# A change to a kernel

A Trainium2 kernel in Tile. Each change is traced through the code before it is run; then its result is given, and at the end why.

## The inputs

From the reference program:

~~~python
D_MODEL = 2048
BATCH = 1
SEQ = 512
DEPTH = 1
ATTN_WIDTH = D_MODEL // 2
ATTN_HEAD_DIM = 128
ATTN_HEADS = ATTN_WIDTH // ATTN_HEAD_DIM
DILATED_BRANCHES = ((128, 1), (512, 4), (2048, 16))
ROPE_THETA = 500000.0
ROPE_DIM = ATTN_HEAD_DIM // 4
HG_WIDTH = D_MODEL - ATTN_WIDTH
HG_EXPAND = 128
HG_HEADS = HG_WIDTH // HG_EXPAND
HG_CHUNK = 64
MIX_WIDTH = ATTN_WIDTH + HG_WIDTH
IN_COLS = 3 * ATTN_WIDTH + 4 * HG_WIDTH
D_FF = 4 * D_MODEL
N_MOD = 6
EPS = 1e-6
kernel_name = 'hybrid_dilated_attn_hgrn2_block'
_drawn_inputs = setup_inputs
def setup_inputs(seed: int = 0) -> dict:
    key = jax.random.key(seed)
    ks = jax.random.split(key, 20)
    f32 = jnp.float32
    nrm = lambda k, shape, scale: jax.random.normal(k, shape, f32) * scale
    gain = lambda k, shape: 1.0 + 0.05 * jax.random.normal(k, shape, f32)
    x = jax.random.normal(ks[0], (BATCH, SEQ, D_MODEL), f32)
    c = jax.random.normal(ks[1], (BATCH, D_MODEL), f32)
    positions = (jnp.arange(SEQ, dtype=jnp.int32)[None, :]
                 + jax.random.randint(ks[2], (BATCH, 1), 0, 4096, dtype=jnp.int32))
    return {
        'x': x,
        'c': c,
        'positions': positions,
        'norm1_w': gain(ks[3], (DEPTH, D_MODEL)),
        'w_ada': nrm(ks[4], (DEPTH, D_MODEL, N_MOD * D_MODEL), 0.5 * D_MODEL ** -0.5),
        'b_ada': nrm(ks[5], (DEPTH, N_MOD * D_MODEL), 0.02),
        'w_in': nrm(ks[6], (DEPTH, D_MODEL, IN_COLS), D_MODEL ** -0.5),
        'q_norm_w': gain(ks[7], (DEPTH, ATTN_HEAD_DIM)),
        'k_norm_w': gain(ks[8], (DEPTH, ATTN_HEAD_DIM)),
        'attn_out_norm_w': gain(ks[9], (DEPTH, ATTN_WIDTH)),
        'hg_lb_logits': nrm(ks[10], (DEPTH + 1, HG_WIDTH), 0.5),
        'hg_norm_w': gain(ks[11], (DEPTH, HG_EXPAND)),
        'w_out': nrm(ks[12], (DEPTH, MIX_WIDTH, D_MODEL), MIX_WIDTH ** -0.5),
        'norm2_w': gain(ks[13], (DEPTH, D_MODEL)),
        'w_ff1': nrm(ks[14], (DEPTH, D_MODEL, D_FF), D_MODEL ** -0.5),
        'w_ff2': nrm(ks[15], (DEPTH, D_FF, D_MODEL), D_FF ** -0.5),
    }
def setup_inputs(seed=0):
    import zlib
    import numpy as np
    out = dict(_drawn_inputs(seed))
    spreads = {}
    factors = {'norm1_w': 4.863,
     'q_norm_w': 8.0,
     'k_norm_w': 8.0,
     'attn_out_norm_w': 31.162,
     'hg_lb_logits': 7.483,
     'hg_norm_w': 7.366,
     'norm2_w': 8.0}
    for name, (base, spread) in spreads.items():
        noise = np.random.default_rng([zlib.crc32(name.encode()), seed]).standard_normal(out[name].shape)
        drawn = base * np.exp(spread * noise) if base else spread * noise
        out[name] = __import__('jax').numpy.asarray(drawn.astype(out[name].dtype))
    for name, factor in factors.items():
        out[name] = (out[name] * factor).astype(out[name].dtype)
    return out
~~~

## The kernel

This version passes the check below. Parts that the changes do not touch are left out, as marked.

~~~python
from contextlib import ExitStack
import concourse.bass as bass
import concourse.tile as tile
from concourse import mybir
from concourse._compat import with_exitstack
from concourse.masks import make_identity
F32 = mybir.dt.float32
F32R = mybir.dt.float32r
I32 = mybir.dt.int32
AF = mybir.ActivationFunctionType
ALU = mybir.AluOpType
AX = mybir.AxisListType
P = 128
D = 2048
S = 512
NK = D // P
NT = S // P
AH = 8
HH = 8
DH = 128
FF = 4 * D
EPS = 1e-6
MAGIC = 12582912.0
# ... lines 24 to 27 left out
NLEV = 6
QS = float(DH) ** -0.5
def _split(nc, pool, src, n=512, eng=None):
    hi = pool.tile([P, 512], F32R, name="whi", tag="whi")[:, 0:n]
    lo = pool.tile([P, 512], F32R, name="wlo", tag="wlo")[:, 0:n]
    nc.scalar.copy(hi, src)
    (eng or nc.vector).tensor_tensor(lo, src, hi.bitcast(F32), op=ALU.subtract)
    return hi, lo
@with_exitstack
def hybrid_block(ctx, tc, x, c, positions, norm1_w, w_ada, b_ada, w_in, q_norm_w, k_norm_w,
                 attn_out_norm_w, hg_lb_logits, hg_norm_w, w_out, norm2_w, w_ff1, w_ff2,
                 lnc, hgmask, inv_freq, out):
    nc = tc.nc
    pe, dve, act, pool = nc.tensor, nc.vector, nc.scalar, nc.gpsimd
    x_t = x[0].rearrange("(t p) d -> p t d", p=P)
    o_t = out[0].rearrange("(t p) d -> p t d", p=P)
# ... lines 44 to 48 left out
    const = ctx.enter_context(tc.tile_pool(name="const", bufs=1))
    pw = ctx.enter_context(ExitStack())
    wr = pw.enter_context(tc.tile_pool(name="wr", bufs=4))
    pa = ctx.enter_context(ExitStack())
    ca = pa.enter_context(tc.tile_pool(name="ca", bufs=1))
    dr = ctx.enter_context(tc.tile_pool(name="dr", bufs=1, space=bass.MemoryType.DRAM))
    ps = ctx.enter_context(tc.tile_pool(name="ps", bufs=4, space=bass.MemoryType.PSUM))
    def bank(name, tag="bg"):
        return ps.tile([P, 512], F32, name=name, tag=tag)
    ident = const.tile([P, P], F32, name="ident")
    make_identity(nc, ident)
    mhalf = const.tile([P, 32], F32, name="mhalf")
    pool.memset(mhalf, -0.5)
    crow = ca.tile([P, P], F32, name="crow", tag="rows")
    nc.sync.dma_start(crow[0:NK], c[0].rearrange("(r p) -> r p", p=P))
    nc.sync.dma_start(crow[NK:2 * NK], norm1_w[0].rearrange("(r p) -> r p", p=P))
    nc.sync.dma_start(crow[2 * NK:P], b_ada[0].rearrange("(r p) -> r p", p=P))
    ps_c = bank("ps_c")
    pe.transpose(ps_c[:, 0:P], crow, ident)
    n1c = const.tile([P, NK], F32, name="n1c")
    dve.tensor_copy(n1c, ps_c[:, NK:2 * NK])
    bcol = const.tile([P, 96], F32, name="bcol")
    dve.tensor_copy(bcol, ps_c[:, 2 * NK:P])
    sc = const.tile([P, NK], F32, name="sc")
    sig_ready = act.activation(sc, ps_c[:, 0:NK], AF.Sigmoid)
    sc_ready = dve.tensor_tensor(sc, ps_c[:, 0:NK], sc, op=ALU.mult)
    rows = ca.tile([P, P], F32, name="rows", tag="rows")
    pool.memset(rows, 0.0)
    posi = ca.tile([NT, P], I32, name="posi")
    pool.dma_start(rows[0:16], norm2_w[0].rearrange("(r p) -> r p", p=P))
    pool.dma_start(rows[16:24], attn_out_norm_w[0].rearrange("(r p) -> r p", p=P))
    pool.dma_start(rows[24:40], hg_lb_logits.rearrange("l (r p) -> (l r) p", p=P))
    pool.dma_start(rows[40:41], hg_norm_w)
    pool.dma_start(posi, positions[0].rearrange("(r p) -> r p", p=P))
    cols = const.tile([P, 48], F32, name="cols")
    n2c, aoc, hgc, posc = cols[:, 0:16], cols[:, 16:24], cols[:, 40:41], cols[:, 44:48]
    rw = ca.tile([P, 2, 32], F32, name="rw")
    wcol = ca.tile([P, 2], F32, name="wcol")
    for i, w in enumerate((q_norm_w, k_norm_w)):
        pool.dma_start(rw[:, i], w[:, 0:32].broadcast_to([P, 32]))
        pool.dma_start(wcol[:, i:i + 1], w.rearrange("o p -> p o"))
    pool.memset(wcol[0:32], 1.0)
    lnc_sb = ca.tile([P, 512], F32, name="lnc_sb")
    pool.dma_start(lnc_sb, lnc)
    hgm = ca.tile([P, NLEV, 32], F32, name="hgm")
    pool.dma_start(hgm, hgmask.rearrange("p (l t) -> p l t", t=32))
    ifq = ca.tile([P, 16], F32, name="ifq")
    pool.dma_start(ifq, inv_freq.broadcast_to([P, 16]))
    def gemv(view, vec, col0, n=512, early=False):
        accs = [(work("acc") if early else gv.tile([P, 512], F32, name="acc"))[:, 0:n] for _ in range(2)]
        nk = 512 // n
        for k0 in range(0, NK, nk):
            raw = spare.pop(0) if early and spare else slot("araw") if early else gv.tile([P, 512], F32, name="araw", bufs=4)
            raw = raw.rearrange("p (k n) -> p k n", n=n)
            nc.sync.dma_start(raw, view[:, k0:k0 + nk, col0:col0 + n])
            for k in range(k0, k0 + nk):
                acc = accs[k % 2]
                if k < 2:
                    dve.tensor_scalar(acc, raw[:, k - k0], vec[:, k:k + 1], None, op0=ALU.mult)
                else:
                    dve.scalar_tensor_tensor(acc, raw[:, k - k0], vec[:, k:k + 1], acc, op0=ALU.mult, op1=ALU.add)
            yield
        gemv.acc = accs
    def run_all(g):
        for _ in g:
            pass
        return gemv.acc
    def to_cols(accs, dst):
        nb = accs[0].shape[1] // P
        parts = 1 if nb == 4 else 2
        if parts == 1:
            dve.tensor_tensor(accs[0], accs[0], accs[1], op=ALU.add)
        yield
        pc = bank("pc")
        for j in range(nb):
            for u in range(parts):
                c = (j * parts + u) * P
                pe.transpose(pc[:, c:c + P], accs[u][:, j * P:(j + 1) * P], ident)
        for j in range(nb):
            c = pc[:, j * parts * P:(j + 1) * parts * P]
            act.activation(c, c, AF.Copy, accum_out=dst[:, j:j + 1])
    g1c = const.tile([P, NK], F32, name="g1c")
    s1c = const.tile([P, NK], F32, name="s1c")
    g2c = const.tile([P, NK], F32, name="g2c")
    s2c = const.tile([P, NK], F32, name="s2c")
    gcol = const.tile([P, NK], F32, name="gcol")
    def mod_cols(kind, b, dst, nw, n=512, early=False):
        for _ in gemv(ada_v, sc, kind * D + b * n, n, early):
            yield
        nb = n // P
        d = dst[:, b * nb:(b + 1) * nb]
        yield from to_cols(gemv.acc, d)
        dve.tensor_tensor(d, d, bcol[:, kind * NK + b * nb:kind * NK + (b + 1) * nb], op=ALU.add)
        if nw is not None:
            mod_cols.last = dve.scalar_tensor_tensor(d, d, 1.0, nw[:, b * nb:(b + 1) * nb], op0=ALU.add, op1=ALU.mult)
        yield
    def mod_rows(kind, dst):
        col = gcol
        for b in range(4):
            yield from mod_cols(kind, b, col, None)
        for _ in range(3):
            yield
        pr = bank("pr")
        pe.transpose(pr[0:NK, 0:P], col, ident)
        row = work("row")
        act.copy(row[0:NK, 0:P], pr[0:NK, 0:P])
        nc.sync.dma_start(dst.rearrange("o (r p) -> (o r) p", p=P), row[0:NK, 0:P])
        yield
    def load_w(view, k0, c0, n=512, eng=None, ahead=True, raws=None):
        with tc.high_priority() if ahead else ExitStack():
            raw = wr.tile([P, 2, n], F32, name="wraw", tag="raw", bufs=4)
            nc.sync.dma_start(raw, view[:, k0:k0 + 2, c0:c0 + n])
            if raws is not None:
                raws[:] = [raw[:, 0], raw[:, 1]]
            return [_split(nc, wr, raw[:, j], n, eng if j else None) for j in range(2)]
    def tok_mm(banks, hi, lo, whi, wlo, first, last):
        for ti in range(NT):
            ts = slice(ti * P, (ti + 1) * P)
            pe.matmul(banks[ti], lhsT=hi[:, ts], rhs=whi, start=first, stop=False)
            pe.matmul(banks[ti], lhsT=hi[:, ts], rhs=wlo, start=False, stop=False)
            pe.matmul(banks[ti], lhsT=lo[:, ts], rhs=whi, start=False, stop=last)
    def ch_mm(banks, hi, lo, whi, wlo, first, last):
        for j in range(len(banks)):
            js = slice(j * P, (j + 1) * P)
            pe.matmul(banks[j], lhsT=whi[:, js], rhs=hi, start=first, stop=False)
            pe.matmul(banks[j], lhsT=whi[:, js], rhs=lo, start=False, stop=False)
            pe.matmul(banks[j], lhsT=wlo[:, js], rhs=hi, start=False, stop=last)
    def rstd_of(dst, ss, n, inv_n):
        dve.tensor_scalar(dst, ss, inv_n, EPS, op0=ALU.mult, op1=ALU.add)
        pool.tensor_tensor(dst, dst, mhalf[:, 0:n], op=ALU.pow)
    io = pa.enter_context(tc.tile_pool(name="io", bufs=30))
    pk = ctx.enter_context(ExitStack())
    gv = pk.enter_context(tc.tile_pool(name="gv", bufs=2))
    wk = pk.enter_context(tc.tile_pool(name="wk", bufs=8))
    atp = pk.enter_context(tc.tile_pool(name="atp", bufs=1))
    sm = pk.enter_context(tc.tile_pool(name="sm", bufs=4))
    edge = ctx.enter_context(tc.tile_pool(name="edge", bufs=1, side="right"))
    edge.tile([P, 24], F32, name="edge_pad")
    ph1 = ctx.enter_context(ExitStack())
    ph0 = ctx.enter_context(ExitStack())
    hp1 = ph1.enter_context(tc.tile_pool(name="hp1", bufs=1, side="right"))
    hp0 = ph0.enter_context(tc.tile_pool(name="hp0", bufs=1, side="right"))
    def slot(name, dt=F32):
        return io.tile([P, 512], dt, name=name, tag="io")
    def work(name, dt=F32):
        return wk.tile([P, 512], dt, name=name, tag="wk")
    def pair(i):
        return [(hp0, hp1)[i % 2].tile([P, S], F32R, name=f"{c}{i}", tag=f"{c}{i}") for c in ("hi", "lo")]
    def split_to(hl, src):
        act.copy(hl[0], src)
        dve.tensor_tensor(hl[1], src, hl[0].bitcast(F32), op=ALU.subtract)
    for i in (*range(0, NK, 2), *range(1, NK, 2)):
        pair(i)
    hhi, hlo, spare = [], [], []
    first_scale = mod_cols(1, 0, g1c, n1c, 256, True)
    for _ in range(8):
        next(first_scale)
    xs = [[slot("xs") for _ in range(4)] for _ in range(NT)]
    ssx = sm.tile([P, NT, 4], F32, name="ssx", bufs=1)
    rx = sm.tile([P, NT], F32, name="rx", bufs=1)
# ... lines 209 to 211 left out
    for q in range(4):
        for ti in range(NT):
            jk = work("jk")
            with tc.issue_after(sc_ready.ins), tc.issue_after(sig_ready.ins):
                if q == 3 and ti % 2:
                    dve.tensor_tensor_reduce(jk, xs[ti][q], xs[ti][q], op0=ALU.mult, op1=ALU.add, scale=1.0, scalar=0.0,
                                             accum_out=ssx[:, ti, q:q + 1])
                else:
                    act.activation(jk, xs[ti][q], AF.Square, accum_out=ssx[:, ti, q:q + 1])
    dve.tensor_reduce(rx, ssx, axis=AX.X, op=ALU.add)
    rstd_of(rx, rx, NT, 1.0 / D)
    run_all(first_scale)
    second_scale = mod_cols(1, 1, g1c, n1c, 256, True)
    spare.extend((hp0, hp1)[k % 2].tile([P, 512], F32, name="araw", tag=f"{c}{k}")
                 for k in range(8, NK) for c in ("hi", "lo"))
    for _ in range(8):
        next(second_scale)
    xnT = []
    for q in range(4):
# ... lines 231 to 235 left out
        for j in range(4):
            pt = bank("ptx")
            for ti in range(NT):
                pe.transpose(pt[:, ti * P:(ti + 1) * P], xs[ti][q][:, j * P:(j + 1) * P], ident)
            t = slot("xnT")
            act.copy(t, pt)
            xnT.append(t)
    def first_groups(c_f, c_q, before, after):
        bt = [bank("prj", tag="mm") for _ in range(4)]
        bc = [bank("prc") for _ in range(2)]
        for k0 in range(0, NK, 2):
            before(k0)
            wt = load_w(win_v, k0, c_f, ahead=False)
            wc = load_w(win_v, k0, c_q, 256, None, ahead=False)
            for j in range(2):
                k = k0 + j
# ... lines 252 to 255 left out
    def scale_block(k0):
        if k0 == 0:
            run_all(second_scale)
        elif k0 < 14:
            run_all(mod_cols(1, k0 // 2 + 1, g1c, n1c, 256, True))
        for k in (k0, k0 + 1):
            scaled(k)
    def shift_start(k0):
        if k0 == 14:
            for _ in range(12):
                bg_step()
    shift_done, behind = set(), []
    def shift_gen(b):
        yield from mod_cols(0, b, s1c, None, 512, True)
        shift_done.add(b)
    def shift_block(k0):
        behind.extend((k0, k0 + 1))
        for _ in range(8):
            bg_step()
        while k0 == NK - 2 and len(shift_done) < 4:
            bg_step()
        for k in [k for k in behind if k // 4 in shift_done]:
            shifted(k)
            behind.remove(k)
    def scaled(k):
        for l, t in zip((hhi, hlo), pair(k)):
            l.append(t)
        act.activation(xnT[k], xnT[k], AF.Copy, scale=g1c[:, k:k + 1])
        act.copy(hhi[k], xnT[k])
        dve.tensor_tensor(hlo[k], xnT[k], hhi[k].bitcast(F32), op=ALU.subtract)
    def shifted(k):
        act.activation(hhi[k], xnT[k], AF.Identity, bias=s1c[:, k:k + 1])
        act.activation(xnT[k], xnT[k], AF.Identity, bias=s1c[:, k:k + 1])
        dve.tensor_tensor(hlo[k], xnT[k], hhi[k].bitcast(F32), op=ALU.subtract)
    bgw = []
    def bg_step():
        while bgw:
            try:
                return next(bgw[0])
            except StopIteration:
                bgw.pop(0)
    tasks = []
    def tick(n=1):
        for _ in range(n):
            while tasks:
                try:
                    next(tasks[0])
                    break
                except StopIteration:
                    tasks.pop(0)
    owed = [0.0]
    def project(c0, mm, rate=1.85, after=None):
        banks = [bank("prj", tag="mm") for _ in range(4)]
        for k0 in range(0, NK, 2):
            for j, (whi, wlo) in enumerate(load_w(win_v, k0, c0, 512, None)):
                k = k0 + j
                mm(banks, hhi[k], hlo[k], whi, wlo, k == 0, k == NK - 1)
                tick()
                owed[0] += rate
# ... lines 315 to 323 left out
    def split_mix():
        if len(mixp) == NK or mix[korder[len(mixp)]] is None:
            return False
        mixp.append(pair(len(mixp)))
        split_to(mixp[-1], mix[korder[len(mixp) - 1]])
        return True
    def split_early(k):
        if k >= 8 and len(mixp) < k - 1:
            split_mix()
    def evac(banks, name):
        ts = []
        for ti in range(NT):
            t = slot(name)
            with tc.high_priority():
                act.copy(t, banks[ti])
            ts.append(t)
        return ts
    def qk_norm(ts, i, rs):
        for ti in range(NT):
            jk = wk.tile([P, 512], F32, name="jk", tag="ev", bufs=2)
            for h in range(4):
                hs = slice(h * DH, (h + 1) * DH)
                act.activation(jk[:, hs], ts[ti][:, hs], AF.Square, accum_out=rs[:, ti, h:h + 1])
            tv = ts[ti].rearrange("p (h d) -> p h d", d=DH)
            x1, x2 = tv[:, :, 0:16], tv[:, :, 16:32]
            r = sm.tile([P, 4, 4, 16], F32, name="rot", bufs=2)
# ... lines 350 to 365 left out
    def qk(c0, name, i):
        ts = evac(project(c0, tok_mm), name)
        rs = sm.tile([P, NT, 4], F32, name=f"rs{i}", bufs=2)
        bgw.insert(0, qk_norm(ts, i, rs))
        return ts if i else (ts, rs)
    def attention(qr, ks, vs):
        qs, rsq = qr
        place = {3: (0, 0), 2: (1, 0), 0: (1, 384), 1: (2, 0)}
        def heads_t(h):
            tT = []
            for i, src in enumerate((qs, ks)):
                pt = bank("ptq")
                for ti in range(NT):
                    pe.transpose(pt[:, ti * P:(ti + 1) * P], src[ti][:, h * DH:(h + 1) * DH], ident)
                t = work("qT")
                act.activation(t, pt, AF.Copy, scale=wcol[:, i:i + 1])
                tT.append(t)
            return tT
        def scores(h, qT, kT):
            lsum = sm.tile([P, NT], F32, name="lsum")
            m = sm.tile([P, NT], F32, name="m")
# ... lines 387 to 416 left out
        def values(h, p_sb, lsum):
            hs = slice(h * DH, (h + 1) * DH)
            po = bank("po")
            for ti in range(NT):
                b, o = place[ti]
                for sj in range(ti + 1):
                    pe.matmul(po[:, ti * P:(ti + 1) * P], lhsT=p_sb[b][:, o + sj * P:o + (sj + 1) * P],
                              rhs=vs[sj][:, hs], start=sj == 0, stop=sj == ti)
            dve.reciprocal(lsum, lsum)
            for ti in range(NT):
                dve.tensor_scalar(qs[ti][:, hs], po[:, ti * P:(ti + 1) * P], lsum[:, ti:ti + 1], None, op0=ALU.mult)
# ... lines 428 to 442 left out
    def attention_out(aos):
        ssa = sm.tile([P, NT, 2], F32, name="ssa", bufs=1)
        ra = sm.tile([P, NT], F32, name="ra", bufs=1)
        for ti in range(NT):
            for u in range(2):
                jk = wk.tile([P, 512], F32, name="jk", tag="ev", bufs=2)
# ... lines 449 to 459 left out
    def to_mix(k, src, hs, wcol):
        pt = bank("ptm")
        for ti in range(NT):
            pe.transpose(pt[:, ti * P:(ti + 1) * P], src[ti][:, hs], ident)
        mix[k] = slot("mix")
        act.activation(mix[k], pt, AF.Identity, scale=wcol)
    at_bufs = []
    def forget(hd, src, f, bias=0.0):
        act.activation(f, src, AF.Sigmoid, bias=bias)
        dve.tensor_scalar(f, f, omlb[:, hd:hd + 1], lb[:, hd:hd + 1], op0=ALU.mult, op1=ALU.add)
    def hgrn_q(ht):
# ... lines 471 to 477 left out
        for q in qs:
            sg = wk.tile([P, 512], F32, name="sg", tag="ev", bufs=2)
# ... lines 480 to 482 left out
        return qs
    def blocks32(dst, lhs, rhs):
        for b in range(16):
            r0 = (b % 4) * 32
            bs = slice(b * 32, b * 32 + 32)
            pe.matmul(dst[r0:r0 + 32, (b // 4) * 32:(b // 4) * 32 + 32], lhsT=lhs[:, bs], rhs=rhs[:, bs],
                      start=True, stop=True)
    def hgrn_head(h, f, q, vs, ss):
        hs = slice(h * DH, (h + 1) * DH)
        AT = at_bufs[h % 2]
        far_sb = atp.tile([P, 6, P], F32, name="far_sb")
# ... lines 494 to 496 left out
        near = sm.tile([P, 4, 32], F32, name="near", bufs=2)
        def level(L):
            with tc.high_priority(offset=400):
                return level_ops(L)
# ... lines 501 to 517 left out
        def masked(src, l0, nl):
            mt = work("mt")[:, 0:nl * P].rearrange("p (l b t) -> p l b t", l=nl, t=32)
            for l in range(nl):
                dve.tensor_tensor(mt[:, l], src[:, l], hgm[:, l0 + l:l0 + l + 1].broadcast_to([P, 4, 32]), op=ALU.mult)
            if nl == 4:
                dve.tensor_tensor(mt[:, 0:2], mt[:, 0:2], mt[:, 2:4], op=ALU.add)
            return mt
# ... lines 525 to 580 left out
        for i, at in enumerate(((0, 1), (2, 3), (0, 2), (0, 3), (1, 2), (1, 3))):
# ... lines 582 to 592 left out
    def hgrn(fs, qs, vs, rs):
        ss = sm.tile([P, 4, NT], F32, name="hss", bufs=2)
        for h in range(4):
            yield from hgrn_head(h, fs[h], qs[h], vs, ss)
        rstd_of(rs.rearrange("p t h -> p (t h)"), ss.rearrange("p t h -> p (t h)"), 16, 1.0 / DH)
    def hg_gate(ht):
# ... lines 599 to 605 left out
        for g in gs:
            sg = wk.tile([P, 512], F32, name="sg", tag="ev", bufs=2)
# ... lines 608 to 610 left out
        return gs
    def hg_out(ht, gs, os_, rs):
        for _ in range(3):
            yield
        for h in range(4):
            hs = slice(h * DH, (h + 1) * DH)
            for ti in range(NT):
                dve.scalar_tensor_tensor(gs[ti][:, hs], os_[h][:, ti * P:(ti + 1) * P], rs[:, h, ti:ti + 1],
                                         gs[ti][:, hs], op0=ALU.mult, op1=ALU.mult)
            yield
            to_mix(8 + ht * 4 + h, gs, hs, hgc)
# ... lines 622 to 624 left out
    gate1 = dr.tile([1, D], F32, name="gate1")
    gate2 = dr.tile([1, D], F32, name="gate2")
# ... lines 627 to 630 left out
    for i in range(2):
        at = ca.tile([P, 4, P], F32, name=f"AT{i}")
        pool.memset(at, 0.0)
        at_bufs.append(at)
    def keep(banks, name, scale=1.0):
        ts = []
        for b in banks:
            t = slot(name)
            act.activation(t, b, AF.Copy, scale=scale)
            ts.append(t)
        return ts
    def shift_through(col0):
        yield from gemv(win_v, s1c, col0, early=col0 < 4096 + 512)
        col = sm.tile([P, 8], F32, name="scol", bufs=2)
        yield from to_cols(gemv.acc, col[:, 0:4])
        for h in range(4):
            if col0 == 3072:
                dve.tensor_scalar(col[:, 4 + h:5 + h], col[:, h:h + 1], QS, None, op0=ALU.mult)
                sg = wk.tile([P, 512], F32, name="sg", tag="ev", bufs=2)
                act.activation(sg, hq0[h], AF.Sigmoid, scale=1.0 / QS, bias=col[:, h:h + 1])
                dve.scalar_tensor_tensor(hq0[h], hq0[h], col[:, 4 + h:5 + h], sg, op0=ALU.add, op1=ALU.mult)
            else:
# ... lines 653 to 659 left out
    with tc.issue_after(mod_cols.last.ins):
        posf = ca.tile([NT, P], F32, name="posf")
        dve.tensor_copy(posf, posi)
        ps_v = bank("ps_v")
        pe.transpose(ps_v[:, 0:P], rows, ident)
        pe.transpose(ps_v[:, P:P + NT], posf, ident[0:NT, 0:NT])
        dve.tensor_copy(cols[:, 0:41], ps_v[:, 0:41])
        dve.tensor_copy(posc, ps_v[:, P:P + NT])
        lbm = ca.tile([P, 8], F32, name="lbm")
        lbe = ca.tile([P, 16], F32, name="lbe")
        lb = ca.tile([P, 8], F32, name="lb")
        omlb = ca.tile([P, 8], F32, name="omlb")
# ... lines 672 to 680 left out
        rot_w = ca.tile([P, 2, 4, NT, 16], F32, name="rot_w")
# ... lines 682 to 709 left out
        for i in range(2):
            for j, (tab, h) in enumerate(((cosT, 0), (sinT, 1), (cosT, 1), (sinT, 0))):
                w = rw[:, i:i + 1, h * 16:(h + 1) * 16].broadcast_to([P, NT, 16])
                pool.tensor_tensor(rot_w[:, i, j], tab, w, op=ALU.mult)
    bt, bc = first_groups(4096 + 512, 3072 + 256, lambda k0: None, shift_block)
    f1 = keep(bt, "f")
    hq0 += keep(bc, "gq", QS)
    later.insert(0, shift_through(4096 + 512))
    ordered = ctx.enter_context(ExitStack())
    ordered.enter_context(tc.manual_schedule(engines={mybir.EngineType.PE}))
    hrs = [sm.tile([P, 4, NT], F32, name=f"hrs{i}", bufs=1) for i in range(2)]
# ... lines 721 to 743 left out
    def project_out(q, rate, after):
        banks = [bank("prj", tag="bg" if q % 2 and i < 2 else "mm") for i in range(4)]
        for i0 in range(0, NK, 2):
            for j, (whi, wlo) in enumerate(load_w(wout_v, korder[i0], q * 512)):
                i = i0 + j
                while q == 0 and len(mixp) <= i:
# ... lines 750 to 761 left out
    def nothing(i):
        pass
    banks = project_out(0, 0, nothing)
# ... lines 765 to 768 left out
    up = pw.enter_context(tc.tile_pool(name="up", bufs=1))
    xr = pw.enter_context(tc.tile_pool(name="xr", bufs=4))
    up_ = ctx.enter_context(ExitStack())
    gp = up_.enter_context(tc.tile_pool(name="gp", bufs=1))
    x1p = up_.enter_context(tc.tile_pool(name="x1p", bufs=1))
    gv = up_.enter_context(tc.tile_pool(name="gv2", bufs=2))
    wk = gv
    gate1_bc = gp.tile([P, D], F32, name="gate1_bc", tag="gate")
# ... lines 777 to 780 left out
    x1 = [[x1p.tile([P, 512], F32, name=f"x1_{ti}_{q}") for q in range(4)] for ti in range(NT)]
    x1d = dr.tile([S, D], F32, name="x1d").rearrange("(t p) d -> p t d", p=P)
    ss2 = const.tile([P, NT, 4], F32, name="ss2")
    r2 = const.tile([P, NT], F32, name="r2")
    uT = [up.tile([P, S], F32, name=f"u{k}") for k in range(NK)]
    h2 = [None] * NK
    def x1_transposed(q, tag):
        yield
        yield
        for j in range(4):
            k = q * 4 + j
            pt = bank("pt2", tag=tag)
            for ti in range(NT):
                pe.transpose(pt[:, ti * P:(ti + 1) * P], x1[ti][q][:, j * P:(j + 1) * P], ident)
            act.activation(uT[k], pt, AF.Copy, scale=g2c[:, k:k + 1])
            yield
    def u_split(k):
        if k < 12:
            h2[k] = pair(k)
            split_to(h2[k], uT[k])
    def residual(q, banks):
        qs_ = slice(q * 512, (q + 1) * 512)
        with tc.high_priority():
            for ti in (2, 3, 0, 1) if q % 2 else range(NT):
                act.copy(x1[ti][q], banks[ti])
        for ti in range(NT):
            t = x1[ti][q]
            dve.tensor_tensor(t, t, gate1_bc[:, qs_], op=ALU.mult)
            dve.tensor_tensor(t, t, xin[ti], op=ALU.add)
            act.activation(xin[ti], t, AF.Square, accum_out=ss2[:, ti, q:q + 1])
            pool.dma_start(x1d[:, ti, qs_], t)
    for q in range(4):
        xin = []
        for ti in range(NT):
            t = xr.tile([P, 512], F32, name="xin", tag="x")
# ... lines 816 to 819 left out
        residual(q, banks)
        tasks.append(x1_transposed(q, "bg" if q < 3 else "mm"))
    while bgw:
        bg_step()
    dve.tensor_reduce(r2, ss2, axis=AX.X, op=ALU.add)
    rstd_of(r2, r2, NT, 1.0 / D)
    def first_hidden():
        banks = [bank("f1") for _ in range(4)]
        accs = [gv.tile([P, 512], F32, name="acc") for _ in range(2)]
        rbc = gv.tile([P, 512], F32, name="rbc", bufs=1)
        raws = []
        for k0 in range(0, NK, 2):
            for j, (whi, wlo) in enumerate(load_w(ff1_v, k0, 0, 512, None, raws=raws)):
                k = k0 + j
                if k >= 12:
# ... lines 835 to 837 left out
                if k < 2:
                    dve.tensor_scalar(accs[k], raws[j], s2c[:, k:k + 1], None, op0=ALU.mult)
                else:
                    dve.scalar_tensor_tensor(accs[k % 2], raws[j], s2c[:, k:k + 1], accs[k % 2], op0=ALU.mult, op1=ALU.add)
                if 2 <= k < 8:
                    tick()
                if k == 8:
                    pr = bank("prow", tag="mm")
                    for ti in range(NT):
                        pe.transpose(pr[:, ti * P:(ti + 1) * P], r2[:, ti:ti + 1].broadcast_to([P, P]), ident)
                    act.copy(rbc, pr)
                if k >= 8:
                    for i in range((k - 8) * 2, (k - 8) * 2 + 2):
                        if i <= k:
                            h2_finish(i, rbc)
        bias = sm2
        run_all(to_cols(accs, bias))
        for j in range(4):
            r = xr.tile([P, 512], F32, name="relu", tag="x")
            dve.tensor_tensor(r, banks[j], rbc, op=ALU.mult)
            act.activation(r, r, AF.Relu, bias=bias[:, j:j + 1])
            yield r
    def h2_finish(k, rbc):
        dve.tensor_tensor(uT[k], uT[k], rbc, op=ALU.mult)
        act.activation(h2[k][0], uT[k], AF.Identity, bias=s2c[:, k:k + 1])
        act.activation(uT[k], uT[k], AF.Identity, bias=s2c[:, k:k + 1])
        dve.tensor_tensor(h2[k][1], uT[k], h2[k][0].bitcast(F32), op=ALU.subtract)
    def hidden(g):
        banks = [bank("f1", tag="mm" if g % 2 else "bg") for _ in range(4)]
        for k0 in range(0, NK, 2):
            for j, (whi, wlo) in enumerate(load_w(ff1_v, k0, g * 512)):
                k = k0 + j
                ch_mm(banks, *h2[k], whi, wlo, k == 0, k == NK - 1)
                if 2 <= k < 14:
                    tick()
        for j in range(4):
            r = xr.tile([P, 512], F32, name="relu", tag="x")
            act.activation(r, banks[j], AF.Relu)
            yield r
    NG = FF // 512
    FORMS = 7
    PLAIN = 4
    KG = 4
    def forms_in_dram(name, n, forms=FORMS):
        return [dr.tile([n * forms * P, 512], F32, name=f"{name}_{c}d").rearrange("(g i p) n -> g i p n", i=forms, p=P)
                for c in ("hi", "lo")]
    fparts, hparts = forms_in_dram("f", NG), forms_in_dram("h", KG, 8)
    def split_out(fs, a, b, stage, in_place, dst):
        hi = stage()[:, 0:b - a]
        lo = fs[:, a:b].bitcast(F32R) if in_place else stage()[:, 0:b - a]
        act.copy(hi, fs[:, a:b])
        dve.tensor_tensor(lo, fs[:, a:b], hi.bitcast(F32), op=ALU.subtract)
        for d, t in zip(dst, (hi, lo)):
            pool.dma_start(d.rearrange("i p n -> p i n"), t.rearrange("p i a t -> p i (a t)").bitcast(F32))
    def make_forms(fs, dst, g, stage, in_place=False):
        a21, a11, a22, a12, s1, s2, s4 = (fs[:, i] for i in range(FORMS))
        dve.tensor_tensor(s1, a21, a22, op=ALU.add)
        dve.tensor_tensor(a21, a11, a21, op=ALU.subtract)
        dve.tensor_tensor(s2, s1, a11, op=ALU.subtract)
        dve.tensor_tensor(s4, a12, s2, op=ALU.subtract)
        yield
        for a, b in ((0, 2), (2, 4), (4, 6), (6, 7)):
            split_out(fs, a, b, stage, in_place, [d[g, a:b] for d in dst])
            yield
    def block(fs, j):
        return fs[:, j % 2 * 2:j % 2 * 2 + 2, j // 2]
    def halves(t):
        return t.rearrange("p (s t) -> p s t", t=256)
    def plain_forms():
        return stg.tile([P, FORMS, 2, 256], F32, name="fs", bufs=1)
    def plain_stage():
        return stg.tile([P, 2, 2, 256], F32R, name="part", bufs=5)
    def input_forms(u):
        xf = stg.tile([P, 4, 2, 256], F32, name="xf", bufs=1)
        s1, s2, s4, s3 = (xf[:, i] for i in range(4))
        for a in range(2):
            ev, od = (halves(uT[4 * u + 2 * a + e]) for e in range(2))
            a21, a11, a22, a12 = ev[:, 0], ev[:, 1], od[:, 0], od[:, 1]
            dve.tensor_tensor(s1[:, a], a21, a22, op=ALU.add)
            dve.tensor_tensor(s3[:, a], a11, a21, op=ALU.subtract)
            dve.tensor_tensor(s2[:, a], s1[:, a], a11, op=ALU.subtract)
            dve.tensor_tensor(s4[:, a], a12, s2[:, a], op=ALU.subtract)
            for d, t in zip(hparts, h2[4 * u + 2 * a]):
                pool.dma_start(d[u, 1, :, a * 256:(a + 1) * 256], t[:, 256:512].bitcast(F32))
        yield
        for a in (0, 2):
            split_out(xf, a, a + 2, plain_stage, False, [d[u, 4 + a:6 + a] for d in hparts])
            yield
    sm2 = const.tile([P, 4], F32, name="f1bias")
    st_ = ctx.enter_context(ExitStack())
    for g in range(PLAIN):
        rs = list(hidden(g) if g else first_hidden())
        if g == 0:
            up_.close()
            stg = st_.enter_context(tc.tile_pool(name="stg", bufs=1, reuse_waits="tile"))
        fs = plain_forms()
        for j, r in enumerate(rs):
            dve.tensor_tensor(block(fs, j), halves(r), halves(r), op=ALU.mult)
        for _ in make_forms(fs, fparts, g, plain_stage):
            pass
        if g == 0:
            tasks.extend(input_forms(u) for u in range(KG))
    while tasks:
        tick()
    st_.close()
    pw.close()
    ph0.close()
    s_ = {}
    pools = {}
    for n, b in (("raw12", 4), ("spl3", 1), ("s15", 1), ("raw22", 4), ("spl1", 1), ("spl2", 1), ("s67", 1), ("raw21", 4),
                 ("fs2", 1), ("stA", 3), ("raw11", 4), ("spl0", 1), ("stB", 1), ("fp", 4)):
        pools[n] = ctx.enter_context(tc.tile_pool(name=n, bufs=b, reuse_waits="tile"))
        if n[0:2] in ("s1", "s6"):
            for i in n[1:3]:
                for t in range(2):
                    s_[int(i), t] = pools[n].tile([P, 512], F32, name=f"s{i}{t}")
# ... lines 954 to 957 left out
    NC = NG // KG
    def operand(src, c, i):
        if src is hparts and i in (4, 2):
            half = slice(256, 512) if i == 2 else slice(0, 256)
            return [[[h2[4 * u + 2 * a + 1][j][:, half] for a in range(2)] for u in range(KG)] for j in range(2)]
        out_ = [[], []]
        for h in range(0, KG, 2):
            for o, d, n in zip(out_, src, "hl"):
                t = pools["fp"].tile([P, 2, 2, 256], F32R, name=f"F{n}")
                g = KG * c + h
                slot_ = (hslot_of if src is hparts else slot_of)[i]
                pool.dma_start(t.rearrange("p g a t -> p g (a t)").bitcast(F32),
                               d[g:g + 2, slot_].rearrange("g p n -> p g n"))
                o.extend([t[:, u, a] for a in range(2)] for u in range(2))
        return out_
    def weights(view, g0, c0, order):
        w = {}
        second = ((1, 1), (0, 1)) if order[1] == 3 else ((0, 1), (1, 1))
        with tc.high_priority():
            for e, n in ((0, 0), *second, (1, 0)):
                for u in range(KG):
                    w[u, e, n] = raw = pools[f"raw{e + 1}{n + 1}"].tile([P, 2, 512], F32, name="raw2")
                    nc.sync.dma_start(raw, view[:, g0 + u, e, :, c0 + n * 512:c0 + (n + 1) * 512])
        return w
    split_done, cast_done = [], []
    def sum_of(dst, a, b, first):
        with tc.issue_after(split_done[7].ins) if first else ExitStack():
            dve.tensor_tensor(dst, a, b, op=ALU.subtract)
    def part(i, u, w, first):
        b11, b12, b21, b22 = (w[u, e, n] for e in range(2) for n in range(2))
        if i == 5:
            sum_of(b11, b12, b11, first)
        if i == 6:
            sum_of(b11, b22, b11, first)
# ... lines 992 to 996 left out
        hi = pools[f"spl{u}"].tile([P, 2, 512], F32R, name="vhi")
        lo = pools[f"spl{u}"].tile([P, 2, 512], F32R, name="vlo")
        cast_done.append(act.copy(hi, src))
        split_done.append(dve.tensor_tensor(lo, src, hi.bitcast(F32), op=ALU.subtract))
        return hi, lo
    def product(i, src, c, w, tag, by_tile, first, early):
        banks = [bank("f2", tag=tag) for _ in range(2)]
        fh, fl = operand(src, c, i)
        def mm(u, whi, wlo, ts_):
            for a in range(2):
                for t in ts_:
                    ts = slice(t * P, (t + 1) * P)
                    first, end = u + a == 0, u + a == KG
                    pe.matmul(banks[t], lhsT=fh[u][a][:, ts], rhs=whi[:, a], start=first, stop=False)
                    pe.matmul(banks[t], lhsT=fh[u][a][:, ts], rhs=wlo[:, a], start=False, stop=False)
                    pe.matmul(banks[t], lhsT=fl[u][a][:, ts], rhs=whi[:, a], start=False, stop=end)
        if by_tile:
            ws = [part(i, u, w, first) for u in range(KG)]
            for t in range(2):
                for u in range(KG):
                    mm(u, *ws[u], (t,))
        else:
            for u in range(KG):
                with tc.high_priority() if early else ExitStack():
                    ws = part(i, u, w, first)
                mm(u, *ws, range(2))
                if u == KG - 1 or src is hparts:
                    tick()
        return banks
    staged = [0]
    def stage():
        staged[0] += 1
        return pools["stB" if staged[0] % 4 == 0 else "stA"].tile([P, 2, 2, 256], F32R, name="part2")
    def turn(b, n, cs):
        fs = pools["fs2"].tile([P, FORMS, 2, 256], F32, name="fs2")
        for j in (0, 2, 1, 3):
            pt = bank("pt3")
            for ti in range(NT):
                pe.transpose(pt[:, ti * P:(ti + 1) * P], cs[((5, 7), (6, 1))[ti // 2][1 - n]][ti % 2][:, j * P:(j + 1) * P],
                             ident)
            act.activation(block(fs, j), halves(pt), AF.Relu)
            if j >= 2:
                v = fs[:, (j - 2) * 2:(j - 2) * 2 + 2]
                act.activation(v, v, AF.Square)
        yield
        yield from make_forms(fs, fparts, 2 * b + n, stage, True)
    def combine(i, t, b, cs, third):
        s1, s5, s6, s7 = (cs[j][t] for j in (1, 5, 6, 7))
        if i in (1, 5):
            act.copy(cs[i][t], b)
        if i == 6:
            dve.tensor_tensor(s6, s1, b, op=ALU.add)
        if i == 7:
            dve.tensor_tensor(s7, s6, b, op=ALU.add)
            dve.tensor_tensor(s6, s6, s5, op=ALU.add)
            dve.tensor_tensor(s5, s5, s7, op=ALU.add)
            if third:
                dve.tensor_tensor(s6, s6, third[t], op=ALU.add)
        if i == 3 and not third:
            dve.tensor_tensor(s6, s6, b, op=ALU.add)
        if i == 4:
            dve.tensor_tensor(s7, s7, b, op=ALU.subtract)
        if i == 2:
            dve.tensor_tensor(s1, s1, b, op=ALU.add)
    def turned(*a):
        tasks.append(turn(*a))
        while len(tasks) > 1:
            tick()
        tick()
    def after(cs):
        return {1: cs[5], 5: cs[6], 6: cs[1], 7: cs[7]}
    cs = {i: [s_[i, t] for t in range(2)] for i in (1, 5, 6, 7)}
    for b in range(PLAIN // 2, NG // 2):
        first = b == PLAIN // 2
        w = weights(ff1_s, 0, b * 1024, first_order if first else order)
        third = None
        if not first:
            before, cs = cs, after(cs)
        for j, i in enumerate(first_order if first else order):
            banks = product(i, hparts, 0, w, "bg" if first and j < 2 else "mm", False, first, first and j < 2)
            if first and i == 3:
                third = banks
# ... lines 1079 to 1088 left out
    late = ctx.enter_context(tc.tile_pool(name="late", bufs=1, side="right", reuse_waits="tile"))
    accs7 = {(i, t): late.tile([P, 512], F32, name=f"a{i}{t}") for i in (3, 4, 2) for t in range(2)}
# ... lines 1091 to 1093 left out
    sums = {(r, n, t): late.tile([P, 512], F32, name=f"d{r}{n}{t}") for r in range(2) for n in range(2) for t in range(2)}
    gates = []
    def gated(y, q, r, n, t):
        d = sums[r, n, t]
        dve.tensor_tensor(y, y, gates[q][:, n], op=ALU.mult)
        dve.tensor_tensor(d, d, y, op=ALU.add)
    def place(q, r, n, t):
        return slice(2 - 2 * r + t, 3 - 2 * r + t), slice(q * 1024 + n * 512, q * 1024 + (n + 1) * 512)
    def residual_in(q):
        if not gates:
            t = pools["fs2"].tile([P, FORMS, 2, 256], F32, name="gate2", tag="fs2")
            gates.extend(t[:, 2 * i:2 * i + 2].rearrange("p i a t -> p i (a t)") for i in range(2))
        act.dma_start(gates[q], gate2[:, q * 1024:(q + 1) * 1024].rearrange("o (n c) -> o n c", n=2)
                      .broadcast_to([P, 2, 512]))
        for (r, n, t), d in sums.items():
            ti, cs = place(q, r, n, t)
            act.dma_start(d, x1d[:, ti, cs].rearrange("p o n -> p (o n)"))
    def store(q, r, n, t):
        ti, cs = place(q, r, n, t)
        nc.sync.dma_start(o_t[:, ti, cs].rearrange("p o n -> p (o n)"), sums[r, n, t])
    def finish(q, i, t, b):
        A = {j: accs7[j, t] for j in order}
        if i != 2:
            dve.tensor_tensor(A[i], A[i], b, op=ALU.add)
        if i == 1:
            dve.tensor_tensor(A[2], A[2], A[1], op=ALU.add)
            gated(A[2], q, 0, 0, t)
        if i == 6:
            dve.tensor_tensor(A[6], A[6], A[1], op=ALU.add)
        if i == 7:
            dve.tensor_tensor(A[7], A[7], A[6], op=ALU.add)
            dve.tensor_tensor(A[6], A[6], A[5], op=ALU.add)
            dve.tensor_tensor(A[5], A[5], A[7], op=ALU.add)
            gated(A[5], q, 1, 1, t)
            store(q, 1, 1, t)
        if i == 3:
            dve.tensor_tensor(A[3], A[3], A[6], op=ALU.add)
            gated(A[3], q, 0, 1, t)
            store(q, 0, 1, t)
        if i == 4:
            dve.tensor_tensor(A[4], A[7], A[4], op=ALU.subtract)
            gated(A[4], q, 1, 0, t)
            store(q, 1, 0, t)
        if i == 2:
            dve.tensor_tensor(A[1], b, gates[q][:, 0], op=ALU.mult)
            dve.tensor_tensor(sums[0, 0, t], sums[0, 0, t], A[1], op=ALU.add)
            store(q, 0, 0, t)
    for q in range(2):
        for c in range(NC):
            w = weights(ff2_s, c * KG, q * 1024, order)
            for j, i in enumerate(order):
                banks = product(i, fparts, c, w, "mm", i == 2 and c == NC - 1, False, False)
                if q + c == 0 and i == 5:
                    turned(NG // 2 - 1, 0, cs)
                for t in range(2):
                    if c == 0:
                        act.copy(accs7[i, t], banks[t])
                    elif c < NC - 1:
                        dve.tensor_tensor(accs7[i, t], accs7[i, t], banks[t], op=ALU.add)
                    else:
                        finish(q, i, t, banks[t])
            if c == 1:
                with tc.issue_after(cast_done[-1].ins):
                    residual_in(q)
    ordered.close()
_INS = ['x', 'c', 'positions', 'norm1_w', 'w_ada', 'b_ada', 'w_in', 'q_norm_w', 'k_norm_w', 'attn_out_norm_w',
        'hg_lb_logits', 'hg_norm_w', 'w_out', 'norm2_w', 'w_ff1', 'w_ff2']
_OUTS = [((1, S, D), 'float32')]
def _constants():
    import numpy as np
    t = np.arange(P)[:, None]
# ... lines 1165 to 1180 left out
    return {"lnc": lnc, "hgmask": np.tile(m, (4, 1)), "inv_freq": inv}
def _program(arrays):
    import concourse.bacc as bacc
    nc = bacc.Bacc("TRN2", target_bir_lowering=False, num_devices=1)
    args = [nc.dram_tensor(n, a.shape, mybir.dt.from_np(a.dtype), kind="ExternalInput").ap()
            for n, a in arrays.items()]
    args.append(nc.dram_tensor("out_0_dram", _OUTS[0][0], F32, kind="ExternalOutput").ap())
    with tile.TileContext(nc, schedule_with_timeline_sim=True) as tc:
        hybrid_block(tc, *args)
    return nc
def kernel(**inputs):
    import numpy as np
    from concourse.bass_utils import run_bass_kernel_spmd
    arrays = {f"in_{n}_dram": np.ascontiguousarray(inputs[n]) for n in _INS}
    arrays.update({f"in_{n}_dram": np.ascontiguousarray(a) for n, a in _constants().items()})
    nc = _program(arrays)
    r = run_bass_kernel_spmd(nc, [arrays], core_ids=[0])
    return r.results[0]["out_0_dram"]
~~~

## The check

Each version is built for the chip and then run in the instruction-level simulator with its race detector on. The run must end, and the outputs must be finite and agree with the reference within bounds. A version can fail by a data race, a semaphore race, a deadlock, NaN or inf, wrong values, a read of memory that it has not written, or a refusal by the build. The simulator fills memory that was never written with NaN and refuses most reads of bytes that still belong to an earlier tile. Tile gives a tile its slot at its first write; tiles of one tag take their slots in the order in which the code first writes them, while other ready work may be reordered; a deadlock over slots is found when the kernel is built.

## Change 1, to the kernel above

~~~diff
--- before.py
+++ after.py
@@ -853,10 +853,8 @@
         bias = sm2
         run_all(to_cols(accs, bias))
         for j in range(4):
-            r = xr.tile([P, 512], F32, name="relu", tag="x")
-            dve.tensor_tensor(r, banks[j], rbc, op=ALU.mult)
-            act.activation(r, r, AF.Relu, bias=bias[:, j:j + 1])
-            yield r
+            dve.tensor_tensor(banks[j], banks[j], rbc, op=ALU.mult)
+            yield banks[j], bias[:, j:j + 1]
     def h2_finish(k, rbc):
         dve.tensor_tensor(uT[k], uT[k], rbc, op=ALU.mult)
         act.activation(h2[k][0], uT[k], AF.Identity, bias=s2c[:, k:k + 1])
@@ -871,9 +869,7 @@
                 if 2 <= k < 14:
                     tick()
         for j in range(4):
-            r = xr.tile([P, 512], F32, name="relu", tag="x")
-            act.activation(r, banks[j], AF.Relu)
-            yield r
+            yield banks[j], 0.0
     NG = FF // 512
     FORMS = 7
     PLAIN = 4
@@ -882,14 +878,15 @@
         return [dr.tile([n * forms * P, 512], F32, name=f"{name}_{c}d").rearrange("(g i p) n -> g i p n", i=forms, p=P)
                 for c in ("hi", "lo")]
     fparts, hparts = forms_in_dram("f", NG), forms_in_dram("h", KG, 8)
-    def split_out(fs, a, b, stage, in_place, dst):
+    def split_out(fs, a, b, stage, in_place, dst, behind=None):
         hi = stage()[:, 0:b - a]
         lo = fs[:, a:b].bitcast(F32R) if in_place else stage()[:, 0:b - a]
         act.copy(hi, fs[:, a:b])
         dve.tensor_tensor(lo, fs[:, a:b], hi.bitcast(F32), op=ALU.subtract)
-        for d, t in zip(dst, (hi, lo)):
-            pool.dma_start(d.rearrange("i p n -> p i n"), t.rearrange("p i a t -> p i (a t)").bitcast(F32))
-    def make_forms(fs, dst, g, stage, in_place=False):
+        with tc.issue_after(behind[-1].ins) if behind else ExitStack():
+            for d, t in zip(dst, (hi, lo)):
+                pool.dma_start(d.rearrange("i p n -> p i n"), t.rearrange("p i a t -> p i (a t)").bitcast(F32))
+    def make_forms(fs, dst, g, stage, in_place=False, behind=None):
         a21, a11, a22, a12, s1, s2, s4 = (fs[:, i] for i in range(FORMS))
         dve.tensor_tensor(s1, a21, a22, op=ALU.add)
         dve.tensor_tensor(a21, a11, a21, op=ALU.subtract)
@@ -897,12 +894,18 @@
         dve.tensor_tensor(s4, a12, s2, op=ALU.subtract)
         yield
         for a, b in ((0, 2), (2, 4), (4, 6), (6, 7)):
-            split_out(fs, a, b, stage, in_place, [d[g, a:b] for d in dst])
+            split_out(fs, a, b, stage, in_place, [d[g, a:b] for d in dst], behind)
             yield
     def block(fs, j):
         return fs[:, j % 2 * 2:j % 2 * 2 + 2, j // 2]
     def halves(t):
         return t.rearrange("p (s t) -> p s t", t=256)
+    def squared(fs, banks):
+        for j in (0, 2, 1, 3):
+            act.activation(block(fs, j), halves(banks[j][0]), AF.Relu, bias=banks[j][1])
+            if j in (2, 3):
+                v = fs[:, (j - 2) * 2:(j - 2) * 2 + 2]
+                act.activation(v, v, AF.Square)
     def plain_forms():
         return stg.tile([P, FORMS, 2, 256], F32, name="fs", bufs=1)
     def plain_stage():
@@ -931,8 +934,7 @@
             up_.close()
             stg = st_.enter_context(tc.tile_pool(name="stg", bufs=1, reuse_waits="tile"))
         fs = plain_forms()
-        for j, r in enumerate(rs):
-            dve.tensor_tensor(block(fs, j), halves(r), halves(r), op=ALU.mult)
+        squared(fs, rs)
         for _ in make_forms(fs, fparts, g, plain_stage):
             pass
         if g == 0:
@@ -966,8 +968,8 @@
                 t = pools["fp"].tile([P, 2, 2, 256], F32R, name=f"F{n}")
                 g = KG * c + h
                 slot_ = (hslot_of if src is hparts else slot_of)[i]
-                pool.dma_start(t.rearrange("p g a t -> p g (a t)").bitcast(F32),
-                               d[g:g + 2, slot_].rearrange("g p n -> p g n"))
+                loads.append(pool.dma_start(t.rearrange("p g a t -> p g (a t)").bitcast(F32),
+                                            d[g:g + 2, slot_].rearrange("g p n -> p g n")))
                 o.extend([t[:, u, a] for a in range(2)] for u in range(2))
         return out_
     def weights(view, g0, c0, order):
@@ -979,7 +981,7 @@
                     w[u, e, n] = raw = pools[f"raw{e + 1}{n + 1}"].tile([P, 2, 512], F32, name="raw2")
                     nc.sync.dma_start(raw, view[:, g0 + u, e, :, c0 + n * 512:c0 + (n + 1) * 512])
         return w
-    split_done, cast_done = [], []
+    split_done, cast_done, loads = [], [], []
     def sum_of(dst, a, b, first):
         with tc.issue_after(split_done[7].ins) if first else ExitStack():
             dve.tensor_tensor(dst, a, b, op=ALU.subtract)
@@ -1029,17 +1031,16 @@
         return pools["stB" if staged[0] % 4 == 0 else "stA"].tile([P, 2, 2, 256], F32R, name="part2")
     def turn(b, n, cs):
         fs = pools["fs2"].tile([P, FORMS, 2, 256], F32, name="fs2")
+        banks = [None] * 4
         for j in (0, 2, 1, 3):
             pt = bank("pt3")
             for ti in range(NT):
                 pe.transpose(pt[:, ti * P:(ti + 1) * P], cs[((5, 7), (6, 1))[ti // 2][1 - n]][ti % 2][:, j * P:(j + 1) * P],
                              ident)
-            act.activation(block(fs, j), halves(pt), AF.Relu)
-            if j >= 2:
-                v = fs[:, (j - 2) * 2:(j - 2) * 2 + 2]
-                act.activation(v, v, AF.Square)
-        yield
-        yield from make_forms(fs, fparts, 2 * b + n, stage, True)
+            banks[j] = pt, 0.0
+        squared(fs, banks)
+        yield
+        yield from make_forms(fs, fparts, 2 * b + n, stage, True, loads if 2 * b + n == NG - 2 else None)
     def combine(i, t, b, cs, third):
         s1, s5, s6, s7 = (cs[j][t] for j in (1, 5, 6, 7))
         if i in (1, 5):
@@ -1152,7 +1153,7 @@
                         dve.tensor_tensor(accs7[i, t], accs7[i, t], banks[t], op=ALU.add)
                     else:
                         finish(q, i, t, banks[t])
-            if c == 1:
+            if c == 1 - q:
                 with tc.issue_after(cast_done[-1].ins):
                     residual_in(q)
     ordered.close()
~~~

### Trace

Step 1. Hunks in the diff's order.
- `first_hidden`: the `relu` tiles (tag "x" of `xr`) go. DVE multiplies `banks[j]` in place and yields the bank with `bias[:, j:j+1]`.
- `hidden`: yields `banks[j], 0.0`; tags "mm" or "bg".
- `split_out`, `make_forms`: new `behind`, an `issue_after` around the two Pool DMAs.
- `squared(fs, banks)`: ScalarE Relu with bias from bank to `block(fs, j)`, Square in place.
- Main PLAIN loop: `squared(fs, rs)` replaces four DVE squarings.
- `operand`, list line: `loads` collects the Pool loads.
- `turn`: four "bg" banks `pt3`, then `squared`; `behind` is `loads` when `2 * b + n == NG - 2`.
- Last loop: `residual_in(q)` at `c == 1 - q`.

Step 2. How many PSUM slots exist? `ps` has `bufs=4`, and `bank` makes a [128, 512] F32 tile, 2048 bytes, one bank. Tags "bg" and "mm" hold four each: 8 banks, the whole PSUM. A tile takes a slot at its first write and frees it after its last access.

Step 3. Which slots does `first_hidden` hold? `banks = [bank("f1") for _ in range(4)]` uses the default `tag="bg"`, so all four "bg" slots. `prow` is "mm", and the pending `x1_transposed(3, "mm")` is "mm" too. Lines 835 to 837 are left out, but the visible declaration fixes the tag, and the later multiply reads all four banks.

Step 4. What else asks for "bg" inside this function? `run_all(to_cols(accs, bias))`. There `accs[0].shape[1]` is 512, so `nb = 4`, `parts = 1`. After the DVE add and the yield comes `pc = bank("pc")`, again tag "bg". Its first write is `pe.transpose(pc[:, c:c + P], ...)` at c = 0. That is the fifth "bg" tile, following f1[0..3], and it needs one of them released.

Step 5. When was f1[0] released before the change? Its last access was `dve.tensor_tensor(r, banks[j], rbc, op=ALU.mult)`. That needs the matmuls into f1[0], `rbc` and a "relu" slot, none of which needs `pc`. So DVE could run it although it stands later in the code than `to_cols`; f1[0] went free, `pc` took the bank, and the bias arrived for `act.activation(r, r, AF.Relu, bias=...)`, which touches only SBUF. The old order was sound because the bias met the data only after it had left PSUM.

Step 6. When is f1[0] released now? DVE writes the product back into `banks[0]`. The last access becomes, in `squared`, `act.activation(block(fs, j), halves(banks[j][0]), AF.Relu, bias=banks[j][1])`, where `banks[0][1]` is `sm2[:, 0:1]`.
Who writes `sm2[:, 0:1]`? `act.activation(c, c, AF.Copy, accum_out=dst[:, j:j + 1])` with `dst = bias = sm2`, and `c` a slice of `pc`. It depends on the transpose into `pc`.

Step 7. Can another f1 bank free the slot instead? Run the four:
- f1[0]: last read needs `sm2[:, 0:1]`, from pc columns 0 to 127.
- f1[1]: needs `sm2[:, 1:2]`, from columns 128 to 255.
- f1[2]: needs `sm2[:, 2:3]`, from columns 256 to 383.
- f1[3]: needs `sm2[:, 3:4]`, from columns 384 to 511.
Every release waits for a read of `pc`, and `pc` cannot be written before one release. The cycle is: transpose into `pc` → slot of an f1 bank → Relu read of that bank → `sm2` column → accumulating copy out of `pc` → transpose into `pc`.

Step 8. Could reordering break the cycle? Could `pc` be written before the f1 banks? Tiles of one tag are first written in code order; the f1 banks are first written at k = 0, and `pc` is created after the k loop. Also `tc.manual_schedule(engines={mybir.EngineType.PE})` is open, and TensorE's traced order puts the f1 matmuls ahead of the transposes. Could a "mm" slot serve? No, `to_cols` takes the default tag. The cycle stands on every schedule.

Step 9. Remaining places. The in-place DVE multiply has one PSUM input, `banks[j]`, and one SBUF input, `rbc`, and writes F32; the Trainium skill's PSUM page allows VectorE one PSUM tensor input and 4-byte writes. ScalarE reading PSUM with a [P, 1] bias is legal. For `hidden(g)`, bias 0.0 needs nothing from PSUM, so banks alternate freely.

Step 10. `squared` by indices: j = 0 fills `fs[:, 0:2, 0]`, j = 2 fills `fs[:, 0:2, 1]`, then the Square covers `fs[:, 0:2]`. j = 1 and 3 fill `fs[:, 2:4]`, squared after j = 3. All four blocks are written before the squares read them, and relu squared is the same value.

Step 11. `turn` now makes all four `pt3` banks before the reads, but each is read by an independent Relu without outside needs; four tiles fit four slots, so no cycle appears.

Step 12. `behind`: `turned(NG // 2 - 1, 0, cs)` gives 2·7 + 0 = 14 = NG − 2. The load that the edge names, `behind[-1]`, belongs to a product of c = 0 on the Pool queue. Group 14 is read only at c = 3 (g = 12 + 2), while one tick per product finishes the five yields within about a product sweep. Loads that the stores follow do not need group 14. No cycle there.

Step 13. `residual_in`: q = 0 at c = 1, q = 1 at c = 0. The second call overwrites `sums` after `store(0, ...)` in code order, and Tile tracks the write after read on each tile. `gates[1]` is another part of the `fs2` tile. The first `finish` for q = 1 is at c = 3, long after. This closes by the traced dependencies.

Step 14. Weighing: the only fault found is the slot cycle of steps 4 to 8, certain and independent of timing. A deadlock over slots is found when the kernel is built, before any value could differ. The forecast is that scheduling stalls at the first transpose into `pc` of `first_hidden`.

Verdict before the run: it deadlocks (chance of passing: 3 in 100).

### Result

The version deadlocked.

~~~text
DeadlockException: Deadlock detected!
Tile pc_10990 (needed by I-10991, InstMatmult from kernel.py::126) is waiting for a slot of tag 'bg' of pool 'ps' (bufs=4); all of that tag's slots are held by f1_10584, f1_10585, f1_10586, f1_10587.
Tile whi_11137 (needed by I-11139, InstTensorCopy from kernel.py::33) is waiting for a slot of tag 'whi' (without tag= or offset=, a tile's tag is its name) of pool 'wr' (bufs=4); all of that tag's slots are held by whi_11050, whi_11054, whi_11084, whi_11088.
Tile wraw_11340 (needed by I-11341, InstDMACopy from kernel.py::160) is waiting for a slot of tag 'raw' of pool 'wr' (bufs=4); all of that tag's slots are held by wraw_11135, wraw_11188, wraw_11234, wraw_11287.
If the tiles on a line above must be live at the same time, raise bufs= for their tag or give some of them another tag.
  line 1197, in kernel: nc = _program(arrays)
  line 1189, in _program: with tile.TileContext(nc, schedule_with_timeline_sim=True) as tc:
~~~

## Trying a fix

Steps 4 to 8 found it: the message's pc_10990, wanted by the transpose I-10991, is the "bg" tile of `to_cols`, and f1_10584 to f1_10587 are the four banks of `first_hidden`. The waits for whi_11137 and wraw_11340 follow from the stalled TensorE.

~~~diff
--- before.py
+++ after.py
@@ -114,5 +114,5 @@
             pass
         return gemv.acc
-    def to_cols(accs, dst):
+    def to_cols(accs, dst, tag="bg"):
         nb = accs[0].shape[1] // P
         parts = 1 if nb == 4 else 2
@@ -120,5 +120,5 @@
             dve.tensor_tensor(accs[0], accs[0], accs[1], op=ALU.add)
         yield
-        pc = bank("pc")
+        pc = bank("pc", tag=tag)
         for j in range(nb):
             for u in range(parts):
@@ -852,5 +852,5 @@
                             h2_finish(i, rbc)
         bias = sm2
-        run_all(to_cols(accs, bias))
+        run_all(to_cols(accs, bias, "mm"))
         for j in range(4):
             dve.tensor_tensor(banks[j], banks[j], rbc, op=ALU.mult)
~~~

With tag "mm", `pc` no longer waits for an f1 bank. Earlier "mm" tiles, `prow` and the `pt2` banks, end in ScalarE reads that need no `pc`; `hidden(1)` takes its "mm" banks afterwards, and the copies free `pc`. PSUM stays at eight banks, and other callers keep "bg". The remaining risk is later and was hidden: four `pt3` banks beside `third`, the edges from `loads`, and the earlier `residual_in(1)`. Each appears to close, though left-out lines touch them. Chance of passing: 85 in 100.

The patched version passed the check.

The pass confirms that `pc` in tag "mm" lets the build finish, and that the later places named in the forecast hold in the check; it was not run on a chip. The patch cures the fault and undoes no line of the change. In return one "mm" slot is lent to `pc`, so a later "mm" tile may have to wait for its copies. That 'whi' and 'raw' wait on the stalled TensorE is likely: the message lists them without linking them.

## Why change 1 failed

The rule that decides the case comes from the stated check and the message: a tile gets its slot at its first write, and when its tag is full it waits until a holder is released. The passing kernel had the same five "bg" tiles. It was protected because its multiply wrote to a `relu` tile in SBUF, so a bank was released without the bias.

On a chip. The build stops while the instructions are being ordered, so no program exists and nothing reaches a chip.

The trace in hindsight. The forecast was right, and for the real cause. Steps 6 and 7 decided it, and step 8 closed the escape by reordering; all three hold. Steps 3 and 4 stand although part of `first_hidden` is left out, and the message confirms their count. Step 11 is wrong that the Relus have no outside needs: they write `fs`, which needs the one slot of `fs2`, as it did before the change; the pass shows that no deadlock came of it. Step 12 estimated when the stores finish from an order of products that is not printed. The failing build did not reach a run of what steps 9 to 13 describe, but the patched version keeps those lines and passed.

To carry over. When a change makes tiles of one tag, in PSUM or SBUF, live until a later operand is ready, find how that operand is produced. If its producer needs a slot of the same full tag and every holder waits for it, the build deadlocks.
